# A change to a kernel

A Trainium2 kernel in Tile. Each change is traced through the code before it is run; then its result is given, and at the end why.

## The reference

~~~python
import jax, jax.numpy as jnp
from jax import lax
import numpy as np
D_MODEL = 1024
BATCH = 1
SEQ = 512
DEPTH = 2
CHUNK = 64
D_MIX = D_MODEL
GM_WIDTH = D_MIX // 2
GM_HEADS = 8
GM_HEAD_DIM = GM_WIDTH // GM_HEADS
GM_BLOCK = 128
SB_WIDTH = D_MIX - GM_WIDTH
SB_HEADS = 8
SB_HEAD_DIM = SB_WIDTH // SB_HEADS
SB_BLOCK = 128
IN_COLS = 2 * GM_WIDTH + 3 * SB_WIDTH
PEER_HEADS = 8
PEER_QUERY_DIM = 256
PEER_HALF = PEER_QUERY_DIM // 2
N_KEYS = 128
N_EXPERTS = N_KEYS * N_KEYS
PEER_TOPK = 16
PEER_BLOCK = 128
ADA_SCALE = 0.5
EPS = 1e-6
kernel_name = "hybrid_gmlp_stickbreaking_peer_adaln"
def rmsnorm(x, g):
    xf = x.astype(jnp.float32)
    y = xf * lax.rsqrt(jnp.mean(xf * xf, axis=-1, keepdims=True) + EPS)
    return (y * g.astype(jnp.float32)).astype(x.dtype)
def spatial_gating(u, v, ws, bs, v_gain):
    B, S, _ = v.shape
    pos_chunk = jnp.arange(GM_BLOCK) // CHUNK
    mask = pos_chunk[None, :] <= pos_chunk[:, None]
    w = jnp.where(mask[None], ws, jnp.zeros_like(ws))
    vh = v.reshape(B, S // GM_BLOCK, GM_BLOCK, GM_HEADS, GM_HEAD_DIM)
    vh = rmsnorm(vh, v_gain.reshape(GM_HEADS, GM_HEAD_DIM))
    z = jnp.einsum('hts,bnshc->bnthc', w, vh) + bs.T[None, None, :, :, None]
    return u * z.reshape(B, S, GM_WIDTH)
def stick_breaking(q, k, v):
    B, S, H, dh = q.shape
    scale = 1.0 / np.sqrt(dh)
    outs = []
    for i in range(S // SB_BLOCK):
        t0, t1 = i * SB_BLOCK, (i + 1) * SB_BLOCK
        qb, kb, vb = q[:, t0:t1], k[:, :t1], v[:, :t1]
        z = jnp.einsum('bthd,bshd->bhts', qb, kb).astype(jnp.float32) * scale
        t_idx = t0 + jnp.arange(SB_BLOCK)[:, None]
        s_idx = jnp.arange(t1)[None, :]
        causal = s_idx < t_idx
        log_beta = jax.nn.log_sigmoid(z)
        log_keep = jnp.where(causal, jax.nn.log_sigmoid(-z), 0.0)
        later = lax.cumsum(log_keep, axis=3, reverse=True) - log_keep
        a = jnp.where(causal, jnp.exp(log_beta + later), 0.0)
        outs.append(jnp.einsum('bhts,bshd->bthd', a.astype(vb.dtype), vb))
    return jnp.concatenate(outs, axis=1)
def mixer(h, w_in, gm_ws, gm_bs, gm_vnorm, out_norm_a, out_norm_b, w_out):
    B, S, _ = h.shape
    proj = h @ w_in
    a_u, a_v, sq, sk, sv = jnp.split(
        proj, [GM_WIDTH, 2 * GM_WIDTH, 2 * GM_WIDTH + SB_WIDTH, 2 * GM_WIDTH + 2 * SB_WIDTH], axis=-1)
    y_a = spatial_gating(jax.nn.gelu(a_u), jax.nn.gelu(a_v), gm_ws, gm_bs, gm_vnorm)
    hs = (B, S, SB_HEADS, SB_HEAD_DIM)
    y_b = stick_breaking(sq.reshape(hs), sk.reshape(hs), sv.reshape(hs)).reshape(B, S, SB_WIDTH)
    y = jnp.concatenate([rmsnorm(y_a, out_norm_a), rmsnorm(y_b, out_norm_b)], axis=-1)
    return y @ w_out
def peer_ffn(h, wq, k1, k2, u_tab, v_tab):
    B, S, D = h.shape
    hb = h.reshape((B * S) // PEER_BLOCK, PEER_BLOCK, D)
    def block(xb):
        q = (xb @ wq).reshape(PEER_BLOCK, PEER_HEADS, 2, PEER_HALF)
        s1 = jnp.einsum('phd,kd->phk', q[:, :, 0], k1).astype(jnp.float32)
        s2 = jnp.einsum('phd,kd->phk', q[:, :, 1], k2).astype(jnp.float32)
        v1, i1 = lax.top_k(s1, PEER_TOPK)
        v2, i2 = lax.top_k(s2, PEER_TOPK)
        cand = (v1[..., :, None] + v2[..., None, :]).reshape(PEER_BLOCK, PEER_HEADS, PEER_TOPK * PEER_TOPK)
        cand_id = (i1[..., :, None] * N_KEYS + i2[..., None, :]).reshape(PEER_BLOCK, PEER_HEADS, PEER_TOPK * PEER_TOPK)
        top_s, top_pos = lax.top_k(cand, PEER_TOPK)
        eid = jnp.take_along_axis(cand_id, top_pos, axis=-1)
        g = jax.nn.softmax(top_s, axis=-1)
        ue = u_tab[eid]
        ve = v_tab[eid]
        act = jax.nn.gelu(jnp.einsum('pd,phkd->phk', xb, ue))
        return jnp.einsum('phk,phkd->pd', g.astype(xb.dtype) * act, ve)
    return lax.map(block, hb).reshape(B, S, D)
def setup_inputs(seed: int = 0) -> dict:
    key = jax.random.key(seed)
    ks = jax.random.split(key, 20)
    f32 = jnp.float32
    nrm = lambda k, shape, s: jax.random.normal(k, shape, f32) * s
    L, D = DEPTH, D_MODEL
    return {
        "x": nrm(ks[0], (BATCH, SEQ, D), 1.0),
        "c": nrm(ks[1], (BATCH, D), 1.0),
        "ada_w": nrm(ks[2], (L, D, 6 * D), ADA_SCALE * D ** -0.5),
        "ada_b": nrm(ks[3], (L, 6 * D), 0.02),
        "norm_mix": 1.0 + nrm(ks[4], (L, D), 0.05),
        "norm_ffn": 1.0 + nrm(ks[5], (L, D), 0.05),
        "w_in": nrm(ks[6], (L, D, IN_COLS), D ** -0.5),
        "gm_ws": nrm(ks[7], (L, GM_HEADS, GM_BLOCK, GM_BLOCK), GM_BLOCK ** -0.5),
        "gm_bs": 1.0 + nrm(ks[8], (L, GM_HEADS, GM_BLOCK), 0.1),
        "gm_vnorm": 1.0 + nrm(ks[9], (L, GM_WIDTH), 0.05),
        "out_norm_a": 1.0 + nrm(ks[10], (L, GM_WIDTH), 0.05),
        "out_norm_b": 1.0 + nrm(ks[11], (L, SB_WIDTH), 0.05),
        "w_out": nrm(ks[12], (L, D_MIX, D), D_MIX ** -0.5),
        "peer_wq": nrm(ks[13], (L, D, PEER_HEADS * PEER_QUERY_DIM), D ** -0.5),
        "peer_k1": nrm(ks[14], (L, N_KEYS, PEER_HALF), PEER_HALF ** -0.5),
        "peer_k2": nrm(ks[15], (L, N_KEYS, PEER_HALF), PEER_HALF ** -0.5),
        "peer_u": nrm(ks[16], (L, N_EXPERTS, D), D ** -0.5),
        "peer_v": nrm(ks[17], (L, N_EXPERTS, D), PEER_HEADS ** -0.5),
        "final_norm": 1.0 + nrm(ks[18], (D,), 0.05),
    }
def reference(x, c, ada_w, ada_b, norm_mix, norm_ffn, w_in, gm_ws, gm_bs, gm_vnorm,
              out_norm_a, out_norm_b, w_out, peer_wq, peer_k1, peer_k2, peer_u, peer_v,
              final_norm):
    c_act = jax.nn.silu(c)
    for l in range(DEPTH):
        mod = c_act @ ada_w[l] + ada_b[l]
        sh1, sc1, g1, sh2, sc2, g2 = jnp.split(mod[:, None, :], 6, axis=-1)
        h = rmsnorm(x, norm_mix[l]) * (1.0 + sc1) + sh1
        x = x + g1 * mixer(h, w_in[l], gm_ws[l], gm_bs[l], gm_vnorm[l],
                           out_norm_a[l], out_norm_b[l], w_out[l])
        h = rmsnorm(x, norm_ffn[l]) * (1.0 + sc2) + sh2
        x = x + g2 * peer_ffn(h, peer_wq[l], peer_k1[l], peer_k2[l], peer_u[l], peer_v[l])
    return rmsnorm(x, final_norm)
_drawn_inputs = setup_inputs
def setup_inputs(seed=0):
    import zlib
    import numpy as np
    out = dict(_drawn_inputs(seed))
    spreads = {}
    factors = {'norm_ffn': 2.988, 'gm_vnorm': 4.664, 'out_norm_a': 3.31, 'out_norm_b': 3.27}
    for name, (base, spread) in spreads.items():
        noise = np.random.default_rng([zlib.crc32(name.encode()), seed]).standard_normal(out[name].shape)
        drawn = base * np.exp(spread * noise) if base else spread * noise
        out[name] = __import__('jax').numpy.asarray(drawn.astype(out[name].dtype))
    for name, factor in factors.items():
        out[name] = (out[name] * factor).astype(out[name].dtype)
    return out
~~~

## The kernel

This version passes the check below. Parts that the changes do not touch are left out, as marked.

~~~python
from contextlib import ExitStack
import numpy as np
import concourse.bass as bass
import concourse.tile as tile
from concourse import mybir
from concourse.masks import make_identity
from concourse._compat import with_exitstack
F32 = mybir.dt.float32
F32R = mybir.dt.float32r
F16 = mybir.dt.float16
BF16 = mybir.dt.bfloat16
I32 = mybir.dt.int32
U32 = mybir.dt.uint32
AF = mybir.ActivationFunctionType
OP = mybir.AluOpType
AX = mybir.AxisListType
PSUM = bass.MemoryType.PSUM
P = 128
L = 2
S = 512
D = 1024
KD = D // P
NTT = S // P
NDT = 3
ND = NDT * P
GT = 3
NH = 8
NK = 128
TOPK = 16
NEXP = NK * NK
EPS = 1e-6
UNIT = 16
NUNIT = NK // UNIT
CH = 2 * UNIT
RING = 3 * UNIT
TG = 16
TB = 512 // CH
GSC = 32768.0
NEG = -3.0e38
NB = [16 // (a + 1) for a in range(16)]
ST = [sum(NB[:a]) for a in range(16)]
NCAND = sum(NB)
PLAN = [((3,), 0, 0),
        ((-1, 4), None, 45), ((-2, 5), 1, 24),
        ((-3, 6), None, 45), ((-4, 7), 2, 24),
        ((-5, 8), None, 45), ((-6,), 3, 4),
        ((-7,), None, 34), ((-8,), None, 35)]
@with_exitstack
def trunk(ctx: ExitStack, tc: tile.TileContext, x, rows1, rows2, ada, w_qk, w_row, w_o, wq, kt, wst,
          vnorm, fnorm, ut, u_rows, v_rows, out):
    nc = tc.nc
    V, A, G, T = nc.vector, nc.scalar, nc.gpsimd, nc.tensor
    cp = ctx.enter_context(tc.tile_pool(name="const", bufs=1))
    st = ctx.enter_context(tc.tile_pool(name="stream", bufs=2))
    xs = cp.tile([P, NTT, D], F32, name="xs")
    for t in range(NTT):
        nc.sync.dma_start(out=xs[:, t], in_=x[t * P:(t + 1) * P, :])
    ident = cp.tile([P, P], F32, name="ident")
    make_identity(nc, ident)
    mhalf = cp.tile([P, 32], F32, name="mhalf")
    V.memset(mhalf, -0.5)
    identb = cp.tile([P, P], BF16, name="identb")
    V.tensor_copy(identb, ident)
    mneg = cp.tile([P, P], BF16, name="mneg")
    V.memset(mneg, 0.0)
    G.affine_select(mneg, mneg, pattern=[[1, P]], compare_op=OP.is_gt, fill=-1.0e30,
                    base=0, channel_multiplier=-1)
    tri0 = cp.tile([P, 2, P], F32, name="tri0")
    V.memset(tri0, -1.0)
    G.affine_select(tri0[:, 0], tri0[:, 0], pattern=[[-1, P]], compare_op=OP.is_ge, fill=0.0,
                    base=0, channel_multiplier=1)
    tri = cp.tile([P, 2, P], F32R, name="tri")
    V.tensor_copy(tri, tri0)
    cols1 = cp.tile([P, P], F32, name="cols1")
    cols2 = cp.tile([P, 40], F32, name="cols2")
    cact = cp.tile([P, KD], F32, name="cact")
    ones = cp.tile([P, 1], F32, name="ones")
    V.memset(ones, 1.0)
    modc = cp.tile([P, L, 48], F32, name="modc")
    def split(dst_hi, dst_lo, src, eng=A):
        if eng is A:
            A.activation(dst_hi, src, AF.Copy)
        else:
            V.tensor_copy(dst_hi, src)
        V.tensor_tensor(dst_lo, src, dst_hi.bitcast(F32), OP.subtract)
    def weights(src):
        raw = st.tile([P, D], F32, name="raw", bufs=3)
        nc.sync.dma_start(out=raw, in_=src)
        hi = st.tile([P, D], F32R, name="hi", bufs=2)
        lo = st.tile([P, D], F32R, name="lo", bufs=2)
        split(hi, lo, raw)
        return hi, lo
    def mm3(o, lh, ll, rh, rl, first, last):
        T.matmul(o, lh, rh, start=first, stop=False)
        T.matmul(o, lh, rl, start=False, stop=False)
        T.matmul(o, ll, rh, start=False, stop=last)
    def ahead(items, n=1):
        ready = []
        for i in range(len(items) + n):
            if i < len(items):
                ready.append(items[i][0]())
            if i >= n:
                items[i - n][1](ready.pop(0))
    def rsqrt_mean(dst, ss, n, w):
        ms = cp.tile([P, 32], F32, name="ms", bufs=2)
        V.tensor_scalar(ms[:, :w], ss, 1.0 / n, EPS, OP.mult, OP.add)
        G.tensor_tensor(dst, ms[:, :w], mhalf[:, :w], OP.pow)
    def col(l, j):
        return cols1[:, 96 + j * 16 + l * 8:96 + j * 16 + l * 8 + 8]
    xstat = [None] * NTT
    def stats(t, sink):
        ss = cp.tile([P, 1], F32, name="ss", bufs=4)
        A.activation(sink, xs[:, t], AF.Square, accum_out=ss)
        xstat[t] = cp.tile([P, 1], F32, name=f"rs{t}", bufs=2)
        rsqrt_mean(xstat[t], ss, D, 1)
    def normed(pool, ps, l, which, dst, after=None):
        sc = pool.tile([P, KD], F32, name="sc")
# ... lines 118 to 120 left out
        for t in [GT] + list(range(NDT)):
            xn = pool.tile([P, D], F32, name="xn", bufs=2)
            V.tensor_scalar_mul(xn, xs[:, t], xstat[t])
            for half in range(2):
                pt = ps.tile([P, 4, P], F32, name="b")
                tk = pool.tile([P, 4, P], F32, name="tk", bufs=2)
                for kk in range(4):
                    k = half * 4 + kk
                    T.transpose(pt[:, kk], xn[:, k * P:(k + 1) * P], ident)
                    A.activation(tk[:, kk], pt[:, kk], AF.Identity, scale=sc[:, k:k + 1],
                                 bias=m[:, 24 * which + k:24 * which + k + 1])
                hi, lo = dst(t, slice(half * 4, half * 4 + 4))
                split(hi, lo, tk, V)
                if after is not None:
                    after(t, half, tk)
    mod_todo = [(l, g, k) for l in range(L) for g in range(6) for k in range(KD)]
    mod_acc = [None]
    def mod_steps(pool, ps, n):
        for _ in range(min(n, len(mod_todo))):
            l, g, k = mod_todo.pop(0)
            aw = pool.tile([P, D], F32, name="aw", bufs=4)
            nc.sync.dma_start(out=aw, in_=ada[l, k * P:(k + 1) * P, g * D:(g + 1) * D])
            if k == 0:
                m = mod_acc[0] = pool.tile([P, D], F32, name="ma", bufs=2)
# ... lines 145 to 148 left out
            if k == KD - 1:
                pm = ps.tile([P, 512], F32, name="b")
                for i in range(KD):
                    T.matmul(pm[:, i:i + 1], m[:, i * P:(i + 1) * P], ones, start=True, stop=True)
                V.tensor_add(modc[:, l, g * 8:g * 8 + 8], pm[:, :8], cols1[:, l * 48 + g * 8:l * 48 + g * 8 + 8])
    def gate_rows(ps, tag, l, g):
        row = cp.tile([P, D], F32, name="grow")
        for half in range(2):
            pg = ps.tile([P, 512], F32, name=tag)
            for kk in range(4):
                c = 24 * g + 16 + half * 4 + kk
                T.transpose(pg[:, kk * P:(kk + 1) * P], modc[:, l, c:c + 1].to_broadcast([P, P]), ident)
            A.activation(row[:, half * 512:(half + 1) * 512], pg, AF.Copy)
        return row
    def residual(row, acc, t, half, tmp):
        sl = slice(half * 512, (half + 1) * 512)
        V.tensor_mul(tmp, acc, row[:, sl])
        V.tensor_add(xs[:, t, sl], xs[:, t, sl], tmp)
    PAIRS = [[(0, 3), (1, 3), (2, 3), (3, 3), (0, 0)], [(0, 1), (1, 1), (0, 2), (1, 2), (2, 2)]]
    SUMS = [[(0, 3, 3), (0, 2, 2), (0, 0, 1)], [(0, 0, 1), (2, 2, 4), (2, 0, 3)]]
    def mixer(l):
        with tc.tile_pool(name="mx", bufs=1) as mx:
            hh = mx.tile([P, KD, S], F32R, name="hh")
            hl = mx.tile([P, KD, S], F32R, name="hl")
            y = mx.tile([P, NTT, D], F32, name="y")
            qk = mx.tile([P, 8, S], F32, name="qk")
            u_, v_, vv = [mx.tile([P, NTT, 512], F32, name=f"uvw{g}") for g in range(3)]
            ws = mx.tile([P, NH, P], F32, name="ws")
            vnr = mx.tile([P, 512], F32, name="vnr")
            ssy = mx.tile([P, 2, NTT], F32, name="ssy")
            rsy = mx.tile([P, 2, NTT], F32, name="rsy")
            ssv = mx.tile([P, NTT, NH], F32, name="ssv")
            rsv = mx.tile([P, NTT, NH], F32, name="rsv")
            fill = (lambda ps, n: mod_steps(mx, ps, n)) if l == 0 else (lambda ps, n: None)
            def ynorm(ps, g):
                for t in range(NTT):
                    A.activation(mx.tile([P, 512], F32, name="tk", bufs=2), y[:, t, g * 512:(g + 1) * 512],
                                 AF.Square, accum_out=ssy[:, g, t:t + 1])
                rsqrt_mean(rsy[:, g], ssy[:, g], 512, NTT)
                for t in range(NTT):
                    V.tensor_scalar_mul(y[:, t, g * 512:(g + 1) * 512], y[:, t, g * 512:(g + 1) * 512],
                                        rsy[:, g, t:t + 1])
                for k in range(4 * g, 4 * g + 4):
                    pt = ps.tile([P, S], F32, name="b")
                    for t in range(NTT):
                        T.transpose(pt[:, t * P:(t + 1) * P], y[:, t, k * P:(k + 1) * P], ident)
                    tk = mx.tile([P, S], F32, name="tk", bufs=2)
                    A.activation(tk, pt, AF.Copy, scale=cols2[:, l * 8 + k:l * 8 + k + 1])
                    split(hh[:, k], hl[:, k], tk, V)
            with tc.tile_pool(name="pps", bufs=8, space=PSUM) as ps, tc.tile_pool(name="nm", bufs=1) as nm:
                if l == 0:
                    r1 = nm.tile([P, P], F32, name="r1")
                    nc.sync.dma_start(out=r1, in_=rows1)
                    r2 = nm.tile([40, P], F32, name="r2")
                    nc.sync.dma_start(out=r2, in_=rows2)
                    pc = ps.tile([P, 512], F32, name="b")
# ... lines 205 to 208 left out
                    ce = nm.tile([P, KD], F32, name="ce")
# ... lines 210 to 213 left out
                    for t in range(NTT):
                        stats(t, y[:, t])
                    fill(ps, 2 * KD)
                normed(nm, ps, l, 0, lambda t, ks: (hh[:, ks, t * P:(t + 1) * P], hl[:, ks, t * P:(t + 1) * P]))
                def qk_item(j):
                    def use(w):
                        wh, wl = w
                        pq = ps.tile([P, S], F32, name="b")
                        for k in range(KD):
                            sl = slice(k * P, (k + 1) * P)
                            mm3(pq, wh[:, sl], wl[:, sl], hh[:, k], hl[:, k], k == 0, k == KD - 1)
                        A.activation(qk[:, j], pq, AF.Copy, scale=0.125 if j < 4 else 1.0)
                        fill(ps, 2)
                    return lambda: weights(w_qk[l, j]), use
                def row_items(src, evict):
                    pr = {}
                    def item(kk):
                        def use(w):
                            wh, wl = [a.rearrange("p (a b) -> p a b", a=2) for a in w]
                            for t in range(NTT):
                                if kk == 0:
                                    pr[t] = ps.tile([P, 512], F32, name="b")
                                ts = slice(t * P, (t + 1) * P)
                                for i in range(2):
                                    k = 2 * kk + i
                                    mm3(pr[t], hh[:, k, ts], hl[:, k, ts], wh[:, i], wl[:, i],
                                        k == 0, k == KD - 1)
                                if kk == 3:
                                    evict(t, pr[t])
                            fill(ps, 2)
# ... lines 244 to 247 left out
                def evict_v(t, pr):
                    A.activation(v_[:, t], pr, AF.Gelu_apprx_tanh)
                    A.activation(vsq[:, t], v_[:, t], AF.Square)
                    V.tensor_reduce(ssv[:, t], vsq[:, t].rearrange("p (h c) -> p h c", c=64), AX.X, OP.add)
                def vnormed():
                    rsqrt_mean(rsv.rearrange("p t h -> p (t h)"), ssv.rearrange("p t h -> p (t h)"), 64, 32)
                    V.tensor_mul(vsq.rearrange(heads, c=64), v_.rearrange(heads, c=64),
                                 rsv[:, :, :, None].to_broadcast([P, NTT, NH, 64]))
                    V.tensor_mul(v_, vsq, vnr[:, None, :].to_broadcast([P, NTT, 512]))
# ... lines 257 to 264 left out
            with tc.tile_pool(name="at", bufs=4) as at, \
                    tc.tile_pool(name="mps", bufs=2, space=PSUM) as ps, \
                    tc.tile_pool(name="zps", bufs=3, space=PSUM) as zps:
                def gating(h):
                    pz = ps.tile([P, NTT, 64], F32, name="b")
                    hs = slice(h * 64, (h + 1) * 64)
                    T.matmul(pz, ws[:, h], v_[:, :, hs], start=True, stop=True)
                    V.scalar_tensor_tensor(y[:, :, hs], pz, cols2[:, 24 + l * 8 + h:25 + l * 8 + h],
                                           u_[:, :, hs], op0=OP.add, op1=OP.mult)
                zs, parts = {}, {}
                halves = [[at.tile([P, 6, P], F32R, name=f"s{p_}{i}", bufs=1) for p_ in "hl"] for i in range(3)]
                for pair in halves:
                    for half in pair:
                        V.memset(half[:, 5].bitcast(F32), 0.0)
                tc.keep_in_program_order(A.preload_act_table_set("natural_log_exp_and_others"))
                def logits(n):
                    p_, r = divmod(n // 2, 2)
                    rw_ = slice(r * 64, (r + 1) * 64)
                    blocks = PAIRS[n % 2]
                    z = zs[n] = zps.tile([P, 8, P], F32, name="z")
                    for b, (i, t) in enumerate(blocks):
                        T.matmul(z[:, b], qk[rw_, 4 + p_, i * P:(i + 1) * P], qk[rw_, p_, t * P:(t + 1) * P],
                                 start=b in (0, 4), stop=False, skip_group_check=True)
                    for b, (i, t) in enumerate(blocks):
                        if i == t:
                            T.matmul(z[:, b], identb, mneg, start=False, stop=False, skip_group_check=True)
                    zf = z[:, :5]
                    e = at.tile([P, 5, P], F32, name="e")
# ... lines 293 to 295 left out
                    V.scalar_tensor_tensor(e, zf, 0.0, e, op0=OP.max, op1=OP.add)
                    sh, sl = halves[n % 3]
                    split(sh[:, :5], sl[:, :5], e, V)
                    parts[n] = (e, sh, sl)
                def keep_sums(n):
                    z = zs[n]
                    e, sh, sl = parts[n]
                    blocks = PAIRS[n % 2]
                    for part in (sh, sl):
                        for o, n_, m in SUMS[n % 2]:
                            src = part[:, m:m + 1].to_broadcast([P, n_, P]) if n_ != 0 else part[:, m:6:5 - m]
                            T.matmul(z[:, o:o + (n_ or 2)], tri[:, 1], src, start=False, stop=False,
                                     skip_group_check=True)
                    for part in (sh, sl):
                        T.matmul(z[:, 0:4], tri[:, 0], part[:, 0:4], start=False, stop=False, skip_group_check=True)
                        T.matmul(z[:, 4:6], tri[:, 0], part[:, 4:6], start=False, stop=False, skip_group_check=True)
                    A.activation(e, z[:, :5], AF.Exp)
                def values(n):
                    e = parts[n][0]
                    h = n // 2
                    blocks = PAIRS[n % 2]
                    po = ps.tile([P, 2, 64], F32, name="b")
                    tiles = sorted({t for _, t in blocks})
                    for b, (i, t) in enumerate(blocks):
                        T.matmul(po[:, tiles.index(t)], e[:, b], vv[:, i, h * 64:(h + 1) * 64],
                                 start=i == 0, stop=i == t)
                    d = tiles[1] - tiles[0]
                    A.activation(y[:, tiles[0]:tiles[1] + 1:d, 512 + h * 64:512 + (h + 1) * 64], po, AF.Copy)
                NU = 2 * NH
                for n in range(NU + 3):
# ... lines 326 to 334 left out
                        values(n - 3)
                    if n < NU:
                        fill(ps, 1)
            with tc.tile_pool(name="ops", bufs=8, space=PSUM) as ps:
                po = {}
                def out_item(half, kk):
                    def use(w):
                        wh, wl = [a.rearrange("p (a b) -> p a b", a=2) for a in w]
                        for t in range(NTT):
                            if kk == 0:
                                po[t] = ps.tile([P, 512], F32, name="b")
                            ts = slice(t * P, (t + 1) * P)
                            for i in range(2):
                                k = 2 * kk + i
                                mm3(po[t], hh[:, k, ts], hl[:, k, ts], wh[:, i], wl[:, i], k == 0, k == KD - 1)
                            if kk == 3:
                                residual(row[0], po[t], t, half, mx.tile([P, 512], F32, name="tk", bufs=2))
                                if half == 1:
                                    stats(t, y[:, t])
                        if half == 0 and kk == 0:
                            ynorm(ps, 1)
                            row[0] = gate_rows(ps, "b", l, 0)
                        fill(ps, 3)
                    return lambda: weights(w_o[l, half, kk]), use
                row = [None]
                ahead([out_item(half, kk) for half in range(2) for kk in range(4)])
                fill(ps, len(mod_todo))
    def peer(l):
        with tc.tile_pool(name="pe", bufs=1) as pe, \
                tc.tile_pool(name="ups", bufs=2, space=PSUM) as ups:
            hh = pe.tile([P, KD, S], F32R, name="hh")
            hl = pe.tile([P, KD, S], F32R, name="hl")
            hrow = pe.tile([P, D], F32, name="hrow")
            ids = pe.tile([P, P], I32, name="ids")
            gg = pe.tile([P, P], F32, name="gg")
            i1t = pe.tile([P, ND], F16, name="i1t")
            i2t = pe.tile([P, ND], F16, name="i2t")
            gt = pe.tile([P, 2, ND], F16, name="gt")
            act = pe.tile([P, RING, ND], F32, name="act")
            def u_item(b):
                def use(w):
                    uh, ul = w
                    pu = ups.tile([P, 512], F32, name="u")
                    for k in range(KD):
                        sl = slice(k * P, (k + 1) * P)
                        mm3(pu[:, :ND], uh[:, sl], ul[:, sl], hh[:, k, :ND], hl[:, k, :ND], k == 0, k == KD - 1)
                    A.activation(act[:, b % RING], pu[:, :ND], AF.Gelu_apprx_tanh)
                return lambda: weights(ut[l, b]), use
            with tc.tile_pool(name="tk", bufs=1) as tk, \
                    tc.tile_pool(name="tps", bufs=6, space=PSUM) as ps:
                ktt = tk.tile([P, 2, P], F32, name="ktt")
                nc.scalar.dma_start(out=ktt, in_=kt[l])
                with tc.tile_pool(name="nm", bufs=1) as nm:
                    def dst(t, ks):
                        return hh[:, ks, t * P:(t + 1) * P], hl[:, ks, t * P:(t + 1) * P]
                    def back(t, half, src):
                        if t == GT:
                            ph = ps.tile([P, 512], F32, name="b")
                            for kk in range(4):
                                T.transpose(ph[:, kk * P:(kk + 1) * P], src[:, kk], ident)
                            A.activation(hrow[:, half * 512:(half + 1) * 512], ph, AF.Copy)
                    normed(nm, ps, l, 1, dst, back)
                order = [GT] + [t for t in range(NTT) if t != GT]
                vals = {t: tk.tile([P, 16, 16], F32, name=f"vals{t}") for t in order}
                idx = {t: tk.tile([P, 16, 16], U32, name=f"idx{t}") for t in order}
                qts = {}
                def q_item(j):
                    def use(w):
                        wh, wl = w
                        pq = ps.tile([P, S], F32, name="b")
                        for k in range(KD):
                            sl = slice(k * P, (k + 1) * P)
                            mm3(pq, wh[:, sl], wl[:, sl], hh[:, k], hl[:, k], k == 0, k == KD - 1)
                        qts[j] = tk.tile([P, S], F32, name="qt", bufs=5)
                        A.activation(qts[j], pq, AF.Copy)
                        if ranked:
                            best(*ranked.pop(0))
                        if j % 4 == 3:
                            ranked.extend((t, j - 3, score(t, j - 3)) for t in order)
                    return lambda: weights(wq[l, j]), use
                ranked = []
                def score(t, j0):
                    psc = ps.tile([P, 4, P], F32, name="b")
                    for jj in range(4):
                        T.matmul(psc[:, jj], qts[j0 + jj][:, t * P:(t + 1) * P], ktt[:, jj % 2],
                                 start=True, stop=True)
                    s = tk.tile([P, 4, P], F32, name="sco", bufs=4)
                    A.activation(s, psc, AF.Copy)
                    return s
                def best(t, j0, s):
                    for jj in range(4):
                        j = j0 + jj
                        V.max(vals[t][:, j, 0:8], s[:, jj])
                        V.max_index(idx[t][:, j, 0:8], vals[t][:, j, 0:8], s[:, jj])
                        V.match_replace(s[:, jj], vals[t][:, j, 0:8], s[:, jj], NEG)
                        V.max(vals[t][:, j, 8:16], s[:, jj])
                        V.max_index(idx[t][:, j, 8:16], vals[t][:, j, 8:16], s[:, jj])
                with tc.tile_pool(name="pk", bufs=1) as pk:
                    startc = pk.tile([P, 16], F16, name="startc")
                    stepc = pk.tile([P, 16], F16, name="stepc")
                    jc = pk.tile([P, 16], F16, name="jc")
                    G.iota(jc, pattern=[[1, 16]], base=0, channel_multiplier=0, allow_small_or_imprecise_dtypes=True)
                    for a in range(16):
                        V.memset(startc[:, a:a + 1], float(ST[a]))
                        V.memset(stepc[:, a:a + 1], float(ST[a] - ST[a - 1]) if a else 0.0)
                    def pick(t):
                        v4 = vals[t].rearrange("p (h e) k -> p h e k", e=2)
                        cand = pk.tile([P, NH, NCAND], F32, name="cand")
# ... lines 443 to 448 left out
                        top = pk.tile([P, NH, 16], F32, name="top")
                        pos = pk.tile([P, NH, 16], U32, name="pos")
# ... lines 451 to 457 left out
                        g = gg if t == GT else pk.tile([P, P], F32, name="g")
# ... lines 459 to 461 left out
                        zz = pk.tile([P, NH], F32, name="zz")
# ... lines 463 to 465 left out
                        idf = pk.tile([P, 16, 16], F16, name="idf")
                        V.tensor_copy(idf, idx[t])
                        dif = pk.tile([P, 16, 16], F16, name="dif")
# ... lines 469 to 471 left out
                        posf = pk.tile([P, NH, 16], F16, name="posf")
                        V.tensor_copy(posf, pos)
                        th = pk.tile([P, NH, 16, 16], F16, name="th")
                        pr = pk.tile([P, NH, 16, 16], F16, name="pr")
                        full = [P, NH, 16, 16]
                        def lookup(dst, tab):
                            V.tensor_tensor(pr, th, tab, OP.mult)
                            V.tensor_reduce(dst.rearrange("p (h k) -> p h k", k=16), pr, AX.X, OP.add)
                        f1 = pk.tile([P, P], F32, name="f1")
                        f2 = pk.tile([P, P], F32, name="f2")
# ... lines 482 to 485 left out
                        bp = pk.tile([P, P], F16, name="bp")
# ... lines 487 to 494 left out
                        else:
                            ts = slice(t * P, (t + 1) * P)
                            pt = ps.tile([P, 4, P], F32, name="b")
                            T.transpose(pt[:, 0], f1, ident)
                            T.transpose(pt[:, 1], f2, ident)
                            T.transpose(pt[:, 2], g, ident)
                            V.tensor_copy(i1t[:, ts], pt[:, 0])
                            V.tensor_copy(i2t[:, ts], pt[:, 1])
                            V.tensor_scalar_mul(gt[:, 0, ts], pt[:, 2], GSC)
                            V.scalar_tensor_tensor(gt[:, 1, ts], pt[:, 2], GSC, gt[:, 0, ts], op0=OP.mult,
                                                   op1=OP.subtract)
                    def u_after(b):
                        prep, use = u_item(b)
                        def also(w):
                            use(w)
                            if b % 8 == 0:
                                best(*ranked.pop(0))
                            if b % 8 == 1:
                                pick(order[b // 8])
                        return prep, also
                    items = [q_item(j) for j in range(16)]
                    for b in range(2 * UNIT):
                        items.append(u_after(b))
                    ahead(items)
            with tc.tile_pool(name="gp", bufs=1) as gp, \
                    tc.tile_pool(name="vps", bufs=1, space=PSUM) as vps:
                iot = gp.tile([P, P, TG], F16, name="iot")
                G.iota(iot, pattern=[[1, P], [0, TG]], base=0, channel_multiplier=0,
                       allow_small_or_imprecise_dtypes=True)
                gacc = gp.tile([P, D], F32, name="gacc")
                dots = gp.tile([P, P], F32, name="dots")
                wgt = gp.tile([P, P], F32, name="wgt")
                V.memset(gacc, 0.0)
                acc = {}
                for t in range(NDT):
                    for half in range(2):
                        acc[t, half] = vps.tile([P, 512], F32, name=f"acc{t}{half}")
                def onehots(c, tg):
                    ts = slice(tg * TG, (tg + 1) * TG)
                    oa = gp.tile([P, P, TG], F16, name="oa", bufs=2)
                    V.tensor_tensor(oa, iot, i2t[:, None, ts].to_broadcast([P, P, TG]), OP.is_equal)
                    m = gp.tile([P, CH, TG], F16, name="om", bufs=1)
                    V.tensor_tensor(m, iot[:, c * CH:(c + 1) * CH], i1t[:, None, ts].to_broadcast([P, CH, TG]),
                                    OP.is_equal)
                    ob = gp.tile([P, 2, CH, TG], F16, name="ob", bufs=2)
                    V.tensor_tensor(ob, m[:, None].to_broadcast([P, 2, CH, TG]),
                                    gt[:, :, None, ts].to_broadcast([P, 2, CH, TG]), OP.mult)
                    return c, tg, oa, ob
                def spread(c, tg, oa, ob):
                    pgs = []
                    for q in range(TG // TB):
                        pg = ups.tile([P, TB, CH], F32, name="u")
                        for i in range(TB):
                            tt = q * TB + i
                            T.matmul(pg[:, i], oa[:, :, tt], ob[:, 0, :, tt], start=True, stop=False)
                            T.matmul(pg[:, i], oa[:, :, tt], ob[:, 1, :, tt], start=False, stop=True)
                        pgs.append(pg)
                    return c, tg, pgs
                def weigh(c, tg, pgs):
                    for q, pg in enumerate(pgs):
                        t0 = tg * TG + q * TB
                        b0 = 0
                        while b0 < CH:
                            s0 = (c * CH + b0) % RING
                            n = min(CH - b0, RING - s0)
                            w = act[:, s0:s0 + n, t0:t0 + TB]
                            V.scalar_tensor_tensor(w, pg[:, :, b0:b0 + n].rearrange("p t i -> p i t"),
                                                   1.0 / GSC, w, op0=OP.mult, op1=OP.mult)
                            b0 += n
                def v_item(b):
                    def prep():
                        v = weights(v_rows[l * NEXP + b * P:l * NEXP + (b + 1) * P, :])
                        wh = gp.tile([P, ND], F32R, name="wh", bufs=2)
                        wl = gp.tile([P, ND], F32R, name="wl", bufs=2)
                        split(wh, wl, act[:, b % RING])
                        return v + (wh, wl)
                    def use(w):
                        vh, vl, wh, wl = w
                        for t in range(NDT):
                            ts = slice(t * P, (t + 1) * P)
                            for half in range(2):
                                sl = slice(half * 512, (half + 1) * 512)
                                mm3(acc[t, half], wh[:, ts], wl[:, ts], vh[:, sl], vl[:, sl], b == 0, b == NK - 1)
                    return prep, use
                def gather(n):
                    r = gp.tile([P, D], F32, name="grow_", bufs=3)
                    G.indirect_dma_start(out=r, out_offset=None, in_=u_rows if n < P else v_rows,
                                         in_offset=bass.IndirectOffsetOnAxis(ap=ids[:, n % P:n % P + 1], axis=0))
                    if n < P:
                        V.scalar_tensor_tensor(r, r, 1.0, hrow, op0=OP.mult, op1=OP.mult,
                                               accum_out=dots[:, n:n + 1])
                        if n == P - 1:
                            A.activation(wgt, dots, AF.Gelu_apprx_tanh)
                            V.tensor_mul(wgt, wgt, gg)
                    else:
                        V.scalar_tensor_tensor(gacc, r, wgt[:, n - P:n - P + 1], gacc, op0=OP.mult, op1=OP.add)
                left = list(range(2 * P))
                def phase(items, chunk, gathers):
                    groups = [] if chunk is None else [(chunk, tg) for tg in range(ND // TG)]
                    n = len(items)
                    ready, hot, done, gone = [], [], 0, 0
                    spreads = []
                    def group_step(more):
                        if spreads:
                            weigh(*spreads.pop(0))
                        fresh = onehots(*groups[done]) if more else None
                        if hot:
                            spreads.append(spread(*hot.pop(0)))
                        if fresh:
                            hot.append(fresh)
                    for i in range(n + 1):
                        if i < n:
                            ready.append(items[i][0]())
                        want = min(len(groups), (i + 1) * len(groups) // n)
                        while done < want:
                            group_step(True)
                            done += 1
                        if i == n:
                            while hot or spreads:
                                group_step(False)
                        if i >= 1:
                            items[i - 1][1](ready.pop(0))
                        want = (i + 1) * gathers // n
                        while gone < want and left:
                            gather(left.pop(0))
                            gone += 1
                def U(u):
                    return [u_item(b) for b in range(u * UNIT, (u + 1) * UNIT)]
                def W(u):
                    return [v_item(b) for b in range(u * UNIT, (u + 1) * UNIT)]
                def mix(a, b):
                    return [i for ab in zip(a, b) for i in ab]
                manual = ExitStack()
                manual.enter_context(tc.manual_schedule())
                for p_ in PLAN:
                    items = [(U if k > 0 else W)(abs(k) - 1) for k in p_[0]]
                    phase(mix(*items) if len(items) == 2 else items[0], p_[1], p_[2])
                while left:
                    gather(left.pop(0))
                manual.close()
                row = gate_rows(ups, "u", l, 1)
                for t in [GT] + list(range(NDT)):
                    for half in range(2):
                        src = gacc[:, half * 512:(half + 1) * 512] if t == GT else acc[t, half]
                        tmp = gp.tile([P, D], F32, name="grow_", bufs=3)
                        residual(row, src, t, half, tmp[:, :512])
                    stats(t, gp.tile([P, D], F32, name="grow_", bufs=3))
    for l in range(L):
        mixer(l)
        peer(l)
    with tc.tile_pool(name="fin", bufs=1) as fin:
        fr = fin.tile([P, D], F32, name="fr")
        nc.sync.dma_start(out=fr, in_=fnorm.to_broadcast([P, D]))
        for t in [GT] + list(range(NDT)):
            o = fin.tile([P, D], F32, name="o", bufs=4)
            V.scalar_tensor_tensor(o, xs[:, t], xstat[t], fr, op0=OP.mult, op1=OP.mult)
            nc.sync.dma_start(out=out[t * P:(t + 1) * P, :], in_=o)
def lay_out(x, c, ada_w, ada_b, norm_mix, norm_ffn, w_in, gm_ws, gm_bs, gm_vnorm, out_norm_a, out_norm_b,
            w_out, peer_wq, peer_k1, peer_k2, peer_u, peer_v, final_norm):
    a = {}
    def blocks(w, n):
        return w.reshape(L, KD, P, n, P).transpose(0, 3, 2, 1, 4).reshape(L, n, P, D)
    def rowblocks(w, n):
        return w.reshape(L, 4, 2, P, n, 512).transpose(0, 4, 1, 3, 2, 5).reshape(L, n, 4, P, D)
    a["x"] = x.reshape(S, D)
    a["rows1"] = np.concatenate([ada_b.reshape(96, P), norm_mix.reshape(16, P), norm_ffn.reshape(16, P)])
# ... lines 661 to 671 left out
    a["fnorm"] = final_norm.reshape(1, D)
    a["ut"] = peer_u.reshape(L, NK, NK, KD, P).transpose(0, 1, 4, 3, 2).reshape(L, NK, P, D)
    a["u_rows"] = peer_u.reshape(L * NEXP, D)
    a["v_rows"] = peer_v.reshape(L * NEXP, D)
    return {k: np.ascontiguousarray(v) for k, v in a.items()}
def kernel(**inputs):
    import concourse.bacc as bacc
    from concourse.bass_utils import run_bass_kernel_spmd
    nc = bacc.Bacc("TRN2", target_bir_lowering=False, num_devices=1)
    arrays = lay_out(**{k: np.asarray(v) for k, v in inputs.items()})
    args = [nc.dram_tensor(f"in_{k}", v.shape, mybir.dt.from_np(v.dtype), kind="ExternalInput").ap()
            for k, v in arrays.items()]
    out = nc.dram_tensor("out_0", (S, D), F32, kind="ExternalOutput").ap()
    with tile.TileContext(nc) as tc:
        trunk(tc, *args, out)
    r = run_bass_kernel_spmd(nc, [{f"in_{k}": v for k, v in arrays.items()}], core_ids=[0])
    return r.results[0]["out_0"].reshape(1, S, D)
~~~

## The check

Each version is built for the chip and then run in the instruction-level simulator with its race detector on. The run must end, and the outputs must be finite and agree with the reference within bounds. A version can fail by a data race, a semaphore race, a deadlock, NaN or inf, wrong values, a read of memory that it has not written, or a refusal by the build. The simulator fills memory that was never written with NaN and refuses most reads of bytes that still belong to an earlier tile. Tile gives a tile its slot at its first write; tiles of one tag take their slots in the order in which the code first writes them, while other ready work may be reordered; a deadlock over slots is found when the kernel is built.

## Change 1, to the kernel above

~~~diff
--- before.py
+++ after.py
@@ -40,6 +40,7 @@
 NB = [16 // (a + 1) for a in range(16)]
 ST = [sum(NB[:a]) for a in range(16)]
 NCAND = sum(NB)
+LOOK = 2
 PLAN = [((3,), 0, 0),
         ((-1, 4), None, 45), ((-2, 5), 1, 24),
         ((-3, 6), None, 45), ((-4, 7), 2, 24),
@@ -65,12 +66,13 @@
     V.memset(mneg, 0.0)
     G.affine_select(mneg, mneg, pattern=[[1, P]], compare_op=OP.is_gt, fill=-1.0e30,
                     base=0, channel_multiplier=-1)
-    tri0 = cp.tile([P, 2, P], F32, name="tri0")
-    V.memset(tri0, -1.0)
-    G.affine_select(tri0[:, 0], tri0[:, 0], pattern=[[-1, P]], compare_op=OP.is_ge, fill=0.0,
-                    base=0, channel_multiplier=1)
     tri = cp.tile([P, 2, P], F32R, name="tri")
-    V.tensor_copy(tri, tri0)
+    with tc.tile_pool(name="init", bufs=1) as ip:
+        tri0 = ip.tile([P, 2, P], F32, name="tri0")
+        V.memset(tri0, -1.0)
+        G.affine_select(tri0[:, 0], tri0[:, 0], pattern=[[-1, P]], compare_op=OP.is_ge, fill=0.0,
+                        base=0, channel_multiplier=1)
+        V.tensor_copy(tri, tri0)
     cols1 = cp.tile([P, P], F32, name="cols1")
     cols2 = cp.tile([P, 40], F32, name="cols2")
     cact = cp.tile([P, KD], F32, name="cact")
@@ -86,8 +88,8 @@
     def weights(src):
         raw = st.tile([P, D], F32, name="raw", bufs=3)
         nc.sync.dma_start(out=raw, in_=src)
-        hi = st.tile([P, D], F32R, name="hi", bufs=2)
-        lo = st.tile([P, D], F32R, name="lo", bufs=2)
+        hi = st.tile([P, D], F32R, name="hi", bufs=3)
+        lo = st.tile([P, D], F32R, name="lo", bufs=3)
         split(hi, lo, raw)
         return hi, lo
     def mm3(o, lh, ll, rh, rl, first, last):
@@ -151,8 +153,7 @@
                 for i in range(KD):
                     T.matmul(pm[:, i:i + 1], m[:, i * P:(i + 1) * P], ones, start=True, stop=True)
                 V.tensor_add(modc[:, l, g * 8:g * 8 + 8], pm[:, :8], cols1[:, l * 48 + g * 8:l * 48 + g * 8 + 8])
-    def gate_rows(ps, tag, l, g):
-        row = cp.tile([P, D], F32, name="grow")
+    def gate_rows(row, ps, tag, l, g):
         for half in range(2):
             pg = ps.tile([P, 512], F32, name=tag)
             for kk in range(4):
@@ -335,7 +336,7 @@
                         values(n - 3)
                     if n < NU:
                         fill(ps, 1)
-            with tc.tile_pool(name="ops", bufs=8, space=PSUM) as ps:
+            with tc.tile_pool(name="ops", bufs=8, space=PSUM) as ps, tc.tile_pool(name="rg", bufs=1) as rg:
                 po = {}
                 def out_item(half, kk):
                     def use(w):
@@ -353,7 +354,7 @@
                                     stats(t, y[:, t])
                         if half == 0 and kk == 0:
                             ynorm(ps, 1)
-                            row[0] = gate_rows(ps, "b", l, 0)
+                            row[0] = gate_rows(rg.tile([P, D], F32, name="grow"), ps, "b", l, 0)
                         fill(ps, 3)
                     return lambda: weights(w_o[l, half, kk]), use
                 row = [None]
@@ -405,7 +406,7 @@
                         for k in range(KD):
                             sl = slice(k * P, (k + 1) * P)
                             mm3(pq, wh[:, sl], wl[:, sl], hh[:, k], hl[:, k], k == 0, k == KD - 1)
-                        qts[j] = tk.tile([P, S], F32, name="qt", bufs=5)
+                        qts[j] = tk.tile([P, S], F32, name="qt", bufs=4)
                         A.activation(qts[j], pq, AF.Copy)
                         if ranked:
                             best(*ranked.pop(0))
@@ -564,17 +565,16 @@
                 def v_item(b):
                     def prep():
                         v = weights(v_rows[l * NEXP + b * P:l * NEXP + (b + 1) * P, :])
-                        wh = gp.tile([P, ND], F32R, name="wh", bufs=2)
-                        wl = gp.tile([P, ND], F32R, name="wl", bufs=2)
-                        split(wh, wl, act[:, b % RING])
+                        ks = slice(b % 2 * NDT, b % 2 * NDT + NDT)
+                        wh, wl = hh[:, ks, ND:], hl[:, ks, ND:]
+                        split(wh, wl, act[:, b % RING].rearrange("p (t c) -> p t c", c=P))
                         return v + (wh, wl)
                     def use(w):
                         vh, vl, wh, wl = w
                         for t in range(NDT):
-                            ts = slice(t * P, (t + 1) * P)
                             for half in range(2):
                                 sl = slice(half * 512, (half + 1) * 512)
-                                mm3(acc[t, half], wh[:, ts], wl[:, ts], vh[:, sl], vl[:, sl], b == 0, b == NK - 1)
+                                mm3(acc[t, half], wh[:, t], wl[:, t], vh[:, sl], vl[:, sl], b == 0, b == NK - 1)
                     return prep, use
                 def gather(n):
                     r = gp.tile([P, D], F32, name="grow_", bufs=3)
@@ -602,18 +602,18 @@
                             spreads.append(spread(*hot.pop(0)))
                         if fresh:
                             hot.append(fresh)
-                    for i in range(n + 1):
+                    for i in range(n + LOOK):
                         if i < n:
                             ready.append(items[i][0]())
                         want = min(len(groups), (i + 1) * len(groups) // n)
                         while done < want:
                             group_step(True)
                             done += 1
-                        if i == n:
+                        if i >= n:
                             while hot or spreads:
                                 group_step(False)
-                        if i >= 1:
-                            items[i - 1][1](ready.pop(0))
+                        if i >= LOOK:
+                            items[i - LOOK][1](ready.pop(0))
                         want = (i + 1) * gathers // n
                         while gone < want and left:
                             gather(left.pop(0))
@@ -632,7 +632,7 @@
                 while left:
                     gather(left.pop(0))
                 manual.close()
-                row = gate_rows(ups, "u", l, 1)
+                row = gate_rows(gp.tile([P, D], F32, name="grow_", bufs=3), ups, "u", l, 1)
                 for t in [GT] + list(range(NDT)):
                     for half in range(2):
                         src = gacc[:, half * 512:(half + 1) * 512] if t == GT else acc[t, half]
~~~

### Trace

1. The diff, hunk by hunk.
- `LOOK = 2`: new constant, used in `phase`.
- `tri0` moves from `const` to a short-lived pool `init`.
- `weights`: tags `hi` and `lo` go from 2 to 3 slots, 4096 B each per partition.
- `gate_rows` takes `row` from its caller and no longer allocates `grow` in `const`.
- Mixer output stage: new pool `rg` holds `grow`.
- `qt`: 5 slots to 4, 2048 B each.
- `v_item`: `wh`/`wl` become slices of `hh`/`hl`, columns 384..511, planes 0..2 or 3..5 by `b % 2`; matmuls index `wh[:, t]`.
- `phase`: preparation runs two items ahead; the drain test is `i >= n`.
- End of `peer`: `row` comes from tag `grow_`, 3 slots.

2. `tri0` in `init`. `V.memset(tri0, -1.0)` writes both planes, `affine_select` rewrites plane 0, `V.tensor_copy(tri, tri0)` reads both. All three are traced before the pool closes, and nothing names `tri0` later. A later tile on those bytes is ordered after the copy by Tile's release of the tile. Closed.

3. Do three `hi`/`lo` slots suffice for `LOOK = 2`? At trip i, preparation i writes a set while items i-2 and i-1 are unused: three sets live. `use(i-2)` then runs, and preparation i+1 takes that freed set. Trip 0 holds one set, trip 1 two, trip 2 three, then two after the use. `raw` is read only inside `split`, so its three slots are freed by the preparation itself. `ahead` with n=1 holds two. The last trips, i=n and i=n+1, prepare nothing and consume items n-2 and n-1. `ready` empties. No slot cycle here.

4. Space, since growth is 8 KiB in `st`. From printed tiles, small ones rounded to 32 B: `const` 20320 (xs 16384, tri 1024, ident 512, cols1 512, modc 384, the rest 1504), `st` 3·3·4096 = 36864, together 57184.
`pe`: 32768 + 4096 + 512 + 512 + 768 + 768 + 1536 + 73728 = 114688, giving 171872.
With `tk` (ktt 1024, vals 4096, idx 4096, qt 8192, sco 8192 = 25600) and the printed `pk` tiles (14016): 211488.
With `gp` instead (iot 4096, gacc 4096, dots and wgt 1024, oa 8192, om 1024, ob 4096, grow_ 12288 = 34816): 206688.
Mixer attention: 57184 + 125248 + 28672 = 211104.
The Trainium skill's SBUF page gives about 208 KiB usable, 212992 B. The printed sums fit, with about 1,300 B the smallest margin; part of `pick` is left out, and a tile there would count. No refusal follows from printed lines.

5. `qt` with four slots. At j=3, `score` for all four tokens reads `qts[0..3]` and is traced before item 4 writes its `qt`. `sco` has four slots; at j=4, 5, 6, 7 one `best` each frees a slot, the j=7 one before the new four scores. At j=15 the same holds, and the last four `best` calls come in `u_after` at b=0, 8, 16, 24. Every wait points back in program order. Closed; only overlap is lost.

6. `gate_rows` rows. In the mixer, `rg` opens with `ops`, and both halves of `row` are written before item (0,3) calls `residual`; closed by `row[0] = gate_rows(...)` at (0,0). In `peer`, `row` holds one of three `grow_` slots until the last `residual`, while `tmp` and the `stats` sink are short-lived. Does the fourth tile wait on `row`'s slot? Tile allocates from a free pool; the first `tmp` is free once its residual ends, so two slots circulate. Under strict rotation this would block, but the slot model is a free pool, so no hang is established.

7. Are `hh[:, 0:6, 384:]` columns dead when `v_item` writes them? `q_item` reads `hh[:, k]` in full, but all 16 q items are used before the `gp` section. `u_item` reads `hh[:, k, :ND]`, columns 0..383. The GT rows for gathering live in `hrow`. The bytes are disjoint from every remaining reader. Operands are legal: F32R, SBUF, [P,128] contiguous stationary slices; `split` gets [P,3,128] on both sides, and `bitcast(F32)` keeps the element size. Closed for foreign readers; reuse among v items is next.

8. Is a two-plane set by `b % 2` enough with `LOOK = 2`? In the old code `wh` and `wl` had two rotating slots and one item of lead. Now they are plain slices, so no slot wait exists: a later preparation simply overwrites, and program order decides what a use reads.
Mixed phase `((-1, 4), None, 45)`: items are W0, U48, W1, U49, .... At trip 2, W1 writes planes 3..5, then `use` of item 0 (W0) reads planes 0..2: correct. At trip 4, W2 writes planes 0..2 after W0 was used at trip 2: correct. Last W, b=15: trip 30 prepares it into planes 3..5, then uses W14 from planes 0..2: correct.
Pure phase `((-6,), 3, 4)`: items are b=80, 81, ..., 95.
- Trip 0: b=80 writes planes 0..2.
- Trip 1: b=81 writes planes 3..5.
- Trip 2: `ready.append(items[i][0]())` prepares b=82, `82 % 2 = 0`, planes 0..2, overwriting the weights of b=80. Only afterwards does `items[i - LOOK][1](ready.pop(0))` run b=80: its `vh`, `vl` are rows of block 80, its `wh`, `wl` name planes 0..2, now block 82's activations.
- Trip 8: b=88 overwrites b=86 before b=86 is used.
- Trips 16 and 17 prepare nothing, so b=94 and b=95 are right.
The section runs inside `tc.manual_schedule()`, and in any case Tile orders the matmuls after the latest traced write.

9. How many blocks suffer? Phases -6, -7 and -8 each lose 14 of 16: b=80..93, 96..109, 112..125, 42 of 128 blocks, in both layers. `acc` then sums act(b+2)·v(b) in place of act(b)·v(b). All data are finite, and the accesses are ordered by Tile's read/write tracking, so neither race nor NaN arises. The first two layers of dependency are consistent; the values are not.

10. `act` under the longer lead. In a mixed phase W b=0 copies slot 0 at trip 0; U b=48 writes slot 0 at its use, trip 3: later. Chunk 1 touches slots 32..47 and 0..15, while W1's unit reads 16..31 and U4's writes 16..31. Chunk 2 touches 16..47 beside slots 0..15; chunk 3 touches 0..31 beside 32..47. Phases drain completely, so no unit crosses. Closed.

11. Drain and gathers. At i=n `want` reaches 24 groups and the `while` empties `hot` and `spreads`; at i=n+1 it finds nothing. The extra trip may take a few more gathers, guarded by `left`; the order stays 0..255, so `dots` is full before `wgt`. Closed.

12. Weighing. Step 8 is certain on every schedule: two plane sets serve three live items in the W-only phases. The build margin in step 4 and the `grow_` tag in step 6 are lesser possibilities. The forecast is a completed run with finite, wrong outputs: a third of the expert blocks of tokens 0..383 carry the weights of the block two further on.

Verdict before the run: it gives wrong values (chance of passing: 3 in 100).

### Result

The version gave wrong values.

~~~text
output 0 (1, 512, 1024): relative error 1.807e-01 (under 2e-2 is asked for); farthest at (0, 329, 546): 1.7727572917938232 for -0.984377920627594
~~~

## Trying a fix

Step 8 found this fault. The farthest element, token 329, lies among tokens 0..383, which the displaced weights feed; the relative error is 1.807e-01 against 2e-2. With the split done in the preparation, `LOOK = 2` needs three weight sets. `hh` and `hl` hold sixteen planes where eighteen are needed, so the third requires storage in `gp`.

~~~diff
--- before.py
+++ after.py
@@ -527,4 +527,5 @@
                 wgt = gp.tile([P, P], F32, name="wgt")
                 V.memset(gacc, 0.0)
+                spare = gp.tile([P, 2, NDT, P], F32R, name="spare")
                 acc = {}
                 for t in range(NDT):
@@ -566,6 +567,6 @@
                     def prep():
                         v = weights(v_rows[l * NEXP + b * P:l * NEXP + (b + 1) * P, :])
-                        ks = slice(b % 2 * NDT, b % 2 * NDT + NDT)
-                        wh, wl = hh[:, ks, ND:], hl[:, ks, ND:]
+                        ks = slice(b % 3 * NDT, b % 3 * NDT + NDT)
+                        wh, wl = (hh[:, ks, ND:], hl[:, ks, ND:]) if b % 3 < 2 else (spare[:, 0], spare[:, 1])
                         split(wh, wl, act[:, b % RING].rearrange("p (t c) -> p t c", c=P))
                         return v + (wh, wl)
~~~

Block b+3 is the next to write the set of block b, and its preparation follows the use of b in every phase. The mixed phases have more distance still. `spare` costs 3072 B, taking the printed `gp` total from 206688 to 209760 B, below the limit of about 208 KiB and below the mixer's 211104. Shapes and dtype match the old slices. A second value fault hidden under the first remains possible, but the ring and chunk order show none. Chance of passing: 93 in 100.

The patched version passed the check.

The pass confirms that a third set removes the wrong values and that `spare` fits; the patched version was not run on a chip. The patch cures the fault and keeps `LOOK = 2`, giving up 3072 B per partition of the space saved. "so the third requires storage in `gp`" is too strong: splitting only after the earlier use would keep two sets. No other printed place needs mending.

## Why change 1 failed

A plain slice has no slot wait: a use reads what the latest write before it in program order left there. This rule comes from the code and the tracking of accesses. Before the change, `wh` and `wl` were tiles of their own in two slots, with one item of lead, so no live set was overwritten. A chip executing the failing order would be harmed too (not run).

The trace in hindsight. Step 8 decided it, and step 9's count of 42 blocks recounts correctly.

Step 11 is false in "At i=n `want` reaches 24 groups": `min(len(groups), (i + 1) * len(groups) // n)` is already 24 at i=n-1. Of the group steps, only the drain of `hot` and `spreads` remains at i=n.

Step 4 left the part of `pick` not printed as an open doubt, and step 6 left the `grow_` slots to a free-pool model. The failing version built and ran to the end, and the patched version keeps both, so neither stops the check.

To carry over. When rotating tiles become hand-picked slices by `b % 2` and the preparation lead grows, count the live items in the phase where such items are adjacent, not only where they alternate with others.
